# A change to a kernel

A Trainium2 kernel in raw Bass. Each change is traced through the code before it is run; then its result is given, and at the end why.

## The inputs

From the reference program:

~~~python
D_MODEL = 2048
BATCH = 1
SEQ = 256
DEPTH = 2
CHUNK = 64
N_MIXERS = 3
NORM_EPS = 1e-6
NEG = -1e30
D_FF = -(-8 * D_MODEL // (3 * 256)) * 256
CONV_WIDTH = 31
MLA_HEADS = D_MODEL // 128
Q_LORA_RANK = 512
KV_LORA_RANK = 512
QK_NOPE_DIM = 128
QK_ROPE_DIM = 64
V_HEAD_DIM = 128
MLA_ROPE_THETA = 10000.0
Q_BLOCK = 128
SWA_HEAD_DIM = 64
SWA_HEADS = D_MODEL // SWA_HEAD_DIM
SWA_KV_HEADS = SWA_HEADS // 8
WINDOW = 128
WINDOW_CHUNKS = WINDOW // CHUNK
SWA_ROPE_THETA = 150000.0
N_CONV_LAYERS = len(range(0, DEPTH, N_MIXERS))
N_MLA_LAYERS = len(range(1, DEPTH, N_MIXERS))
N_SWA_LAYERS = len(range(2, DEPTH, N_MIXERS))
kernel_name = 'hybrid_chunk_causal_conv_mla_swa_encoder'
~~~

The reference program's inputs, by name, type and shape:

~~~text
x: float32 [1, 256, 2048]
positions: int32 [1, 256]
attn_norm_g: float32 [2, 2048]
ffn_norm_g: float32 [2, 2048]
final_norm_g: float32 [2048]
conv_w_pw1: float32 [1, 2048, 4096]
conv_b_pw1: float32 [1, 4096]
conv_w_dw: float32 [1, 31, 2048]
conv_b_dw: float32 [1, 2048]
conv_ln_g: float32 [1, 2048]
conv_ln_b: float32 [1, 2048]
conv_w_pw2: float32 [1, 2048, 2048]
conv_b_pw2: float32 [1, 2048]
mla_w_dq: float32 [1, 2048, 512]
mla_q_norm_g: float32 [1, 512]
mla_w_uq: float32 [1, 512, 3072]
mla_w_dkv: float32 [1, 2048, 576]
mla_kv_norm_g: float32 [1, 512]
mla_w_ukv: float32 [1, 512, 4096]
mla_w_o: float32 [1, 2048, 2048]
swa_w_qkv: float32 [0, 2048, 2560]
swa_b_qkv: float32 [0, 2560]
swa_sinks: float32 [0, 32]
swa_w_o: float32 [0, 2048, 2048]
swa_b_o: float32 [0, 2048]
ffn_w_gate: float32 [2, 2048, 5632]
ffn_w_up: float32 [2, 2048, 5632]
ffn_w_down: float32 [2, 5632, 2048]
~~~

## The kernel

This version passes the check below. Parts that the changes do not touch are left out, as marked.

~~~python
from contextlib import ExitStack
import numpy as np
import concourse.bass as bass
from concourse import mybir
from concourse.alu_op_type import AluOpType as ALU
F32 = mybir.dt.float32
F32R = mybir.dt.float32r
I32 = mybir.dt.int32
ACT = mybir.ActivationFunctionType
AX = mybir.AxisListType
P = 128
D = 2048
S = 256
TT = S // P
KT = D // P
DFF = 5632
CH = 512
GK = 4
KG = KT // GK
RING = 4
LANDED = 64
EPS = 1e-6
TAPS = 31
HALO = TAPS - 1
CC = D // CH
CM = CH // P
HALVES = 2 * CC
# ... lines 28 to 39 left out
LORA = 512
LT = LORA // P
# ... lines 42 to 46 left out
FC = DFF // CH
G_PW1 = 0
G_PW2 = G_PW1 + 2 * CC * KG
G_DQ = G_PW2 + CC * KG
G_DKV = G_DQ + KG
G_KR = G_DKV + KG
# ... lines 53 to 68 stand in the diff
    return F_FIRST + F_CHUNK * c + n
def in_last(q):
# ... lines 71 to 81 stand in the diff
def f_before(q, slot_of):
    return max((r for r in range(q) if slot_of(r) == slot_of(q)), default=None)
def f_sum(q):
# ... lines 85 to 93 stand in the diff
def dve_tap0(s):
    return prod_tap0(s) + PROD_TAPS[s]
DVE_STEP = [1 + 2 * sum(TAPS - dve_tap0(r) + 1 for r in range(s)) for s in range(HALVES + 1)]
R_ATTN, R_FFN, R_LNG, R_LNB, R_BDW, R_QN, R_KVN = 0, 32, 64, 80, 96, 112, 116
# ... lines 98 to 111 left out
def encoder(nc, x, positions, attn_norm_g, ffn_norm_g, final_norm_g, conv_w_pw1, conv_b_pw1, conv_w_dw,
# ... lines 113 to 115 left out
    with ctx:
        def sb(name, shape, dt=F32):
            return ctx.enter_context(nc.sbuf_tensor(name, shape, dt))
        def sem(name):
            return ctx.enter_context(nc.semaphore(name))
        resid = sb("resid", [P, TT, D])
        with nc.sbuf_tensor("s_hi", [P, 4, GK, P], F32R) as s_hi:
            with nc.sbuf_tensor("s_lo", [P, 4, GK, P], F32R) as s_lo:
                pass
        ytmp = sb("ytmp", [P, TT, D])
        x_hi = sb("x_hi", [P, KT, S], F32R)
        x_lo = sb("x_lo", [P, KT, S], F32R)
        raw = sb("raw", [P, RING, GK * CH])
        w_hi = sb("w_hi", [P, RING, GK * CH], F32R)
# ... lines 130 to 141 stand in the diff
        rlat = sb("rlat", [P, 2])
        rcomb = sb("rcomb", [P, 2])
        ssq = sb("ssq", [P, TT, CC])
# ... lines 145 to 148 left out
        rstd = sb("rstd", [P, 2])
        newton = sb("newton", [P, 2])
        bn = sb("bn", [P, TT, HALVES, 6])
        mv = sb("mv", [P, TT, 2])
        shift = sb("shift", [P, TT])
        nmax = sb("nmax", [P, 4])
# ... lines 155 to 160 stand in the diff
        ones = scratch[:, 2688:2688 + P]
        diag_r = scratch[:, 2816:2816 + S].rearrange("p (t c) -> p t c", t=TT)
        rstd_bc = scratch[:, 3072:3072 + S]
        x_t = ytmp[:, :, :].rearrange("p t d -> p (t d)")
        ang, a_top, a_low, frac, turns, whole, pos_f, pos_i = [scratch[:, S * n:S * n + S] for n in range(8)]
        vbuf = scratch[:, 0:CM * (S + HALO)].rearrange("p (m s) -> p m s", m=CM)
        o = CM * (S + HALO)
        acc = scratch[:, o:o + CM * S].rearrange("p (m s) -> p m s", m=CM)
# ... lines 169 to 179 stand in the diff
        q_raw = scratch[:, 1536:1792]
        prob = scratch[:, 2048:2816].rearrange("p (a f) -> p a f", a=2)
        pT = scratch[:, 2816:3584].rearrange("p (a f) -> p a f", a=2)
# ... lines 183 to 190 left out
        k_raw = ytmp[0:ROPE, 0, 1792:2048]
        rstd_rows = ytmp[:, 0, 1792:2048].rearrange("p (t c) -> p t c", t=TT)
# ... lines 193 to 200 stand in the diff
        small_in = sem("small_in")
        freq_in = sem("freq_in")
# ... lines 203 to 209 left out
        group_used = sem("group_used")
# ... lines 211 to 227 left out
        xlo_done = sem("xlo_done")
# ... lines 229 to 234 left out
        conv_tr = sem("conv_tr")
# ... lines 236 to 242 left out
        f_in = [sem(f"f_in{n}") for n in range(F_RAW_SLOTS)]
        f_added = [sem(f"f_added{n}") for n in range(2)]
# ... lines 245 to 251 stand in the diff
        q1_done = sem("q1_done")
# ... lines 253 to 259 stand in the diff
        alo_done = sem("alo_done")
        lat_tr = sem("lat_tr")
# ... lines 262 to 292 left out
        def wait_lo(eng, g, i=None, per=0):
            if is_added(g):
                eng.wait_ge(lo_added[g % RING], 16 * (g // KG))
            elif g < G_PW2:
                eng.wait_ge(lo_dve, g if g < KG else KG + ADDED_FROM * (g // KG - 1) + g % KG)
# ... lines 298 to 304 stand in the diff
            eng.wait_ge(f_lo_done, F_ALL * l + q + 1)
        def wait_f_used(eng, l, q):
            eng.wait_ge(f_used, F_ALL * l + q + 1)
# ... lines 308 to 311 left out
        def chunk_no(l, c):
            return (FC - 1) * l + c - 1
        def w_of(l, p, c):
            wg, wu, wd = ffn_w_gate[l], ffn_w_up[l], ffn_w_down[l]
            if p in DOWN:
# ... lines 317 to 323 stand in the diff
        def prod_slot(s, n):
            r = (PROD_ADD[s] + n - 1) % PROD_SLOTS
            return row_bc[:, CH * r:CH * r + CH]
        def norm_counts(n):
            return KT * n
# ... lines 329 to 340 left out
        def _(sp):
            def load(src, g, i=None, per=0, cols=CH, tiles=GK):
                slot = g % RING
# ... lines 344 to 350 stand in the diff
                             src).then_inc(raw_in[slot], LANDED)
            def tile_rows(w, rows, cols):
                return w.rearrange("(k p) n -> p k n", p=P)[:, rows, cols]
            x_t = x[0].rearrange("(t p) d -> p t d", p=P)
            for t in range(TT):
                sp.dma_start(resid[:, t, :], x_t[:, t, :]).then_inc(x_in[t], 16)
            w1 = conv_w_pw1[0].rearrange("(k p) (h n) -> p k h n", p=P, h=2)
            def pw1_loads(s):
                for j in range(KG):
                    g = G_PW1 + KG * s + j
                    slot = g % RING
                    if g >= RING and in_float32(g - RING):
                        sp.wait_ge(group_used, g - RING + 1)
# ... lines 364 to 384 left out
            def ffn_loads(l):
                wg, wu, wd = ffn_w_gate[l], ffn_w_up[l], ffn_w_down[l]
                def f_load(q, src):
                    before = f_before(q, f_raw)
                    if before is not None:
                        wait_f_lo(sp, l, before)
                    elif q < RING:
                        wait_lo(sp, G_END[l] - RING + q)
                    elif l == 0:
                        sp.wait_ge(out_added, TT)
# ... lines 395 to 429 stand in the diff
            for j in range(KG):
                load(tile_rows(mla_w_dkv[0], slice(GK * j, GK * j + GK), slice(0, CH)), G_DKV + j)
            load(tile_rows(mla_w_dkv[0], slice(0, KT), slice(LORA, LORA + ROPE)), G_KR, cols=ROPE, tiles=KT)
            def pair_loads(g, h, i=None, per=0, step=0):
                base = 0 if i is None else i * step
                slot = g % RING
                wait_lo(sp, g - RING, i, per)
# ... lines 437 to 457 left out
        def _(pool):
# ... lines 459 to 487 left out
            def weight_sums(l):
                def add(c, p):
                    q = f_pos(c, p)
# ... lines 491 to 499 stand in the diff
            half = ROPE // 2
            eye = ident[:, :].rearrange("p (h r) -> p h r", h=2)
            swap2 = swap.rearrange("p (h r) -> p h r", h=2)
            pool.tensor_scalar(swap2[:, :, 0:half], eye[:, :, half:ROPE], -1.0, None, ALU.mult).then_inc(swaps, 1)
# ... lines 504 to 519 left out
        def _(act):
# ... lines 521 to 564 left out
            def last_diagonals(part):
                for n in range(part * DIAG_PART, (part + 1) * DIAG_PART):
                    w, mm = n // 2, n % 2
                    act.activation(diag_last[:, mm, w, :], ident[:, :], ACT.Copy,
                                   scale=tap_col[:, w, KT - 2 + mm:KT - 1 + mm]).then_inc(diag_done, 1)
# ... lines 570 to 636 left out
            def gain_and_sigmoid(b):
# ... lines 638 to 640 left out
                for kk in range(2):
                    k = 2 * b + kk
                    act.activation(z_buf[:, b % 2, S * kk:S * kk + S], ps[:, b, S * kk:S * kk + S], ACT.Identity,
                                   bias=vec_col[:, R_LNB + k:R_LNB + k + 1],
                                   scale=vec_col[:, R_LNG + k:R_LNG + k + 1]).then_inc(z_done, 1)
                act.wait_ge(z_done, 2 * b + 2)
                act.activation(z_sig[:, b % 2, :], z_buf[:, b % 2, :], ACT.Sigmoid).then_inc(z_sig_done, 1)
            gain_and_sigmoid(0)
            for b in range(KT // 2):
                if b < KT // 2 - 1:
                    gain_and_sigmoid(b + 1)
                act.wait_ge(z_act_done, b + 1)
# ... lines 653 to 660 stand in the diff
                else:
                    act.wait_ge(group_used, G_END[l] - RING + q + 1)
                act.activation(f_w_tile(w_hi, l, q), f_raw_tile(l, q), ACT.Copy).then_inc(f_hi_done, 1)
            def square(l):
                for g in range(G_END[l] - CC * KG + RING, G_END[l]):
                    hi(g)
                for q in range(3):
                    f_hi(l, q)
            act.wait_ge(xlo_done, norm_counts(1) + KT)
# ... lines 670 to 683 stand in the diff
                        act.activation(a_hi[:, hidden_slot(c), 2 * b:2 * b + 2, :].rearrange("p k s -> p (k s)"), ps[:, hidden_bank(c) + b, :],
                                       ACT.Copy).then_inc(ahi_done, 1)
# ... lines 686 to 731 stand in the diff
                if l == 0:
                    end = G_DQ
# ... lines 734 to 750 left out
            def latent_hi(which, bank, gain):
                for k in range(LT):
                    if k % 2 == 0:
                        act.wait_ge(lat_tr, 2 * which + k // 2 + 1)
                    act.activation(a_hi[:, which, k, :], ps[:, bank + k // 2, S * (k % 2):S * (k % 2) + S], ACT.Copy,
                                   scale=vec_col[:, gain + k:gain + k + 1]).then_inc(ahi_done, 1)
# ... lines 757 to 804 left out
            norm(5, R_FFN + KT)
            ffn(1)
# ... lines 807 to 813 stand in the diff
                    act.wait_ge(rstd_ready, RSTD[6] + t)
                    act.activation(ytmp[:, t, 0:D // 2], ytmp[:, t, 0:D // 2], ACT.Copy,
                                   scale=rstd[:, t:t + 1]).then_inc(rows_act, 1)
                    act.wait_ge(rows_act, t + 1)
                    act.dma_start(out_t[:, t, 0:D // 2], ytmp[:, t, 0:D // 2]).then_inc(stored, 16)
        @block.vector
        def _(dve):
            links = [0]
            def link(ins):
                links[0] += 1
                ins.then_inc(chain, 1)
                dve.wait_ge(chain, links[0])
# ... lines 826 to 829 left out
            def f_lo(l, q):
                dve.wait_ge(f_hi_done, F_ALL * l + q + 1)
                dve.tensor_tensor(f_w_tile(w_lo, l, q), f_raw_tile(l, q), hi32(f_w_tile(w_hi, l, q)),
                                  ALU.subtract).then_inc(f_lo_done, 1)
            def inv_sqrt(root=rstd, c=slice(0, TT)):
# ... lines 835 to 837 left out
                for step in range(3):
                    link(dve.scalar_tensor_tensor(newton[:, c], root[:, c], -0.5, root[:, c], ALU.mult, ALU.mult))
                    link(dve.tensor_tensor(newton[:, c], newton[:, c], stat[:, c], ALU.mult))
                    last = dve.scalar_tensor_tensor(root[:, c], newton[:, c], 1.5, root[:, c], ALU.add, ALU.mult)
# ... lines 842 to 1054 left out
            def final_rows_and_norm():
                for idx, (n, t) in enumerate(FINAL):
# ... lines 1057 to 1060 left out
                    if (n, t) in TILE_END:
# ... lines 1062 to 1064 left out
                        inv_sqrt(c=slice(t, t + 1)).then_inc(rstd_ready, 1)
                        dve.wait_ge(rstd_ready, RSTD[6] + t)
                        dve.wait_ge(scaled_g, idx + 1)
                        dve.tensor_scalar(ytmp[:, t, D // 2:], ytmp[:, t, D // 2:], rstd[:, t:t + 1], None,
                                          ALU.mult).then_inc(rows_dve, 1)
            def ffn(l):
                def hidden(c):
                    for b in range(2):
                        dve.wait_ge(ahi_done, AHI[l] + 2 * c + b + 1)
# ... lines 1074 to 1091 stand in the diff
                    for t in range(TT):
                        wait_f_used(dve, l, q)
                        cols = slice(CH * n, CH * n + CH)
                        dve.tensor_tensor(resid[:, t, cols], resid[:, t, cols], ps[:, 4 + (2 * n + t) % 4, :],
                                          ALU.add).then_inc(out_added, 1)
                def x_sums():
                    a11, a12 = x_sum[:, 0:GK, 0:P], x_sum[:, GK:2 * GK, 0:P]
                    a21, a22 = x_sum[:, 0:GK, P:S], x_sum[:, GK:2 * GK, P:S]
                    s1, s2, s3, s4 = [s_sum[:, n, :, :] for n in range(4)]
                    dve.wait_ge(xlo_done, norm_counts((2, 5)[l]) + 2 * GK)
                    link(dve.tensor_tensor(x_sum, hi32(x_hi[:, 0:2 * GK, :]), hi32(x_lo[:, 0:2 * GK, :]), ALU.add))
                    link(dve.tensor_tensor(s1, a21, a22, ALU.subtract))
# ... lines 1104 to 1123 stand in the diff
                    dve.tensor_tensor(ps[:, 3, :], ps[:, 3, :], q167, ALU.subtract).then_inc(mixed, 1)
                def parts_lo(c, *parts):
                    for p in parts:
                        f_lo(l, f_pos(c, p))
                f_lo(l, 3)
# ... lines 1129 to 1179 stand in the diff
                        add(n, F_LAST + n)
                        if n in (1, 2):
                            chunk_lo(3, n - 1, R_ATTN + KT)
# ... lines 1183 to 1239 left out
            def pair_out(h, i=None):
                for a in range(2):
                    dve.wait_ge(xhi_done, val(norm_counts(4) + 2 * h + a + 1, i, 4))
                    dst, high = (x_lo[:, 2 * h + a, :], x_hi[:, 2 * h + a, :]) if i is None else \
# ... lines 1244 to 1297 left out
        def _(pe):
# ... lines 1299 to 1455 left out
            def ffn(l, x_count, added):
                def three_of(q, dst, lhs, first, last):
                    wh, wl = w_rows(w_hi, ring_slot(l, f_w(q))), w_rows(w_lo, ring_slot(l, f_w(q)))
                    for kk in range(GK):
                        ah, al = lhs(kk)
                        ins = product(ps[:, dst, :], three(ah, al, wh[:, kk, :], wl[:, kk, :]), first and kk == 0,
                                      last and kk == GK - 1, skip=True)
                    return ins
                def x_tile(j, t):
                    toks = slice(P * t, P * t + P)
                    return lambda kk: (x_hi[:, GK * j + kk, toks], x_lo[:, GK * j + kk, toks])
                def s_tile(n):
                    return lambda kk: (s_hi[:, n - 1, kk, :], s_lo[:, n - 1, kk, :])
                def first_half(part):
                    for j in range(KG):
# ... lines 1471 to 1473 left out
                        if part == 0:
                            pe.wait_ge(xlo_done, x_count + GK * (j + 1))
# ... lines 1476 to 1481 left out
                                              j == 0 and kk == 0, j == KG - 1 and kk == GK - 1)
                        ins.then_inc(f_used, 1)
# ... lines 1484 to 1500 stand in the diff
                        for kk in range(2):
                            for t in range(TT):
                                m = 2 * b + kk
                                ins = pe.transpose(ps[:, hidden_bank(c) + b, S * kk + P * t:S * kk + P * t + P],
                                                   ff_h[:, t, P * m:P * m + P], ident[:, :])
                        ins.then_inc(ff_tr, 1)
                def down(c, n, q):
                    wait_f_lo(pe, l, q)
                    wh, wl = w_rows(w_hi, ring_slot(l, f_w(q))), w_rows(w_lo, ring_slot(l, f_w(q)))
                    for t in range(TT):
                        block_no = 2 * n + t
                        if block_no >= 2 or c == FC - 1:
                            pe.wait_ge(out_added, added + TT * CC * c + block_no - 3)
                        for kk in range(LT):
                            if block_no == 0 and kk % 2 == 0:
                                pe.wait_ge(alo_done, AHI[l] + 2 * c + kk // 2 + 1)
                            ins = product(ps[:, 4 + block_no % 4, :],
                                          three(a_hi[:, hidden_slot(c), kk, P * t:P * t + P],
# ... lines 1519 to 1564 stand in the diff
                def down_last(added):
                    for idx, (n, t) in enumerate(FINAL):
                        wait_f_lo(pe, l, F_LAST + n)
                        if idx < 4:
                            pe.wait_ge(out_added, added + idx - 3)
                        elif idx >= 4:
                            pe.wait_ge(out_added, added + FINAL.index((n - 2, t)) + 1)
                        wh, wl = w_rows(w_hi, ring_slot(l, f_w(F_LAST + n))), w_rows(w_lo, ring_slot(l, f_w(F_LAST + n)))
                        for kk in range(LT):
                            if idx == 0 and kk % 2 == 0:
                                pe.wait_ge(alo_done, AHI[l] + 2 * (FC - 1) + kk // 2 + 1)
# ... lines 1576 to 1749 left out
~~~

## The check

Each version is built for the chip and then run in the instruction-level simulator with its race detector on. The run must end, and the outputs must be finite and agree with the reference within bounds. A version can fail by a data race, a semaphore race, a deadlock, NaN or inf, wrong values, a read of memory that it has not written, or a refusal by the build. The simulator fills memory that was never written with NaN and refuses most reads of bytes that still belong to an earlier tile. The race detector takes semaphore waits and drains, with what follows from them, as order. Queue order serves between TensorE's matmuls and transposes, except in the row-tile case below; on another engine it does not order a compute instruction's write after an earlier compute instruction's read, whatever the distance. It also counts as data races, when nothing orders them, two engines on one PSUM bank and 32-partition quadrant, reads included; two matmuls from different row tiles of one tiling mode into one bank and quadrant; and two Pool instructions in which different Q7 cores both read or both write the same 16 partitions, the cores being counted from each operand's start partition. A wait on an engine's compute instruction covers its earlier compute instructions. Most reads of SBUF or PSUM bytes last written under another tensor's name are refused, padding included.

## Change 1, to the kernel above

~~~diff
--- before.py
+++ after.py
@@ -53,16 +53,19 @@
 G_ATT = G_KR + 1
 G_WO = G_ATT + 2 * PAIRS
 G_END = {0: G_PW2 + CC * KG, 1: G_WO + CC * KG}
-Q1, Q3, Q5, D0, D1, Q6, D2, Q7, D3, Q2, G2, Q4, G3, U2, U3 = range(15)
+Q1, Q2, Q3, Q4, Q5, Q6, Q7, H1, H2, H3, H4, H5, H6, H7, D0, D1, D2, D3 = range(18)
 DOWN = (D0, D1, D2, D3)
-ORDER = (Q1, Q3, Q5, D0, D1, Q6, D2, Q7, D3, Q2, G2, Q4, G3, U2, U3)
-ORDER_LAST = (Q1, Q3, Q5, D0, D1, Q6, Q2, Q7, G2, G3, Q4, U2, U3, D2, D3)
-F_CHUNK = 15
+H_SUMS = (H5, H7, H6, H4)
+ORDER = (Q1, H1, Q3, Q5, D0, H5, D1, Q6, H6, H3, D2, Q7, H7, H2, Q4, H4, Q2, D3)
+ORDER_LAST = (Q1, H1, Q3, Q5, D0, H5, D1, Q6, H6, H3, Q2, Q7, H7, H2, Q4, H4, D2, D3)
+F_CHUNK = 18
 F_FIRST = 2 * KG
 F_LAST = F_FIRST + F_CHUNK * (FC - 1)
 F_ALL = F_LAST + CC
-F_RAW = {Q1: 0, Q5: 0, Q6: 0, Q4: 0, Q3: 1, Q7: 1, D0: 4, D1: 2, D2: 3, D3: 4, Q2: 2, G2: 3, G3: 4, U2: 2, U3: 3}
-F_RAW_LAST = {**F_RAW, D0: 4, D1: 2, Q2: 3, G2: 4, G3: 2, U2: 3, U3: 4, D2: 2, D3: 3}
+F_RAW = {Q1: 0, Q5: 0, Q6: 0, Q4: 0, Q3: 1, Q7: 1, Q2: 1, H1: 2, H5: 2, H6: 2, H4: 2, H3: 3, H2: 3, D3: 3,
+         D0: 4, D1: 4, D2: 4, H7: 5}
+F_RAW_LAST = {**F_RAW, Q2: 4, D3: 1}
+F_RAW_DOWN = (0, 2, 3, 1)
 def f_pos(c, p):
     return F_FIRST + F_CHUNK * (c - 1) + (ORDER if c < FC - 1 else ORDER_LAST).index(p)
 def f_next(c, n):
@@ -71,11 +74,13 @@
     return q >= F_LAST - F_CHUNK
 def f_part(q):
     return (ORDER_LAST if in_last(q) else ORDER)[(q - F_FIRST) % F_CHUNK]
+def f_chunk(q):
+    return 1 + (q - F_FIRST) // F_CHUNK
 def f_raw(q):
     if q < F_FIRST:
         return q % RING
     if q >= F_LAST:
-        return q - F_LAST
+        return F_RAW_DOWN[q - F_LAST]
     return (F_RAW_LAST if in_last(q) else F_RAW)[f_part(q)]
 def f_w(q):
     return q % RING
@@ -85,9 +90,11 @@
     return F_FIRST <= q < F_LAST and f_part(q) in (Q5, Q6, Q4, Q7)
 def ring_slot(l, slot):
     return (slot + G_END[l]) % RING if slot < RING else slot
+def f_loads(q):
+    return not (F_FIRST <= q < F_LAST and f_part(q) in H_SUMS)
 F_RAW_SLOTS = RING + 1
-F_LOADED = [sum((f_raw(r), f_sum(r)) == (f_raw(q), f_sum(q)) for r in range(q + 1)) for q in range(F_ALL)]
-F_LAYER = {(n, added): sum((f_raw(q), f_sum(q)) == (n, added) for q in range(F_ALL))
+F_LOADED = [sum((f_raw(r), f_sum(r)) == (f_raw(q), f_sum(q)) and f_loads(r) for r in range(q + 1)) for q in range(F_ALL)]
+F_LAYER = {(n, added): sum((f_raw(q), f_sum(q)) == (n, added) and f_loads(q) for q in range(F_ALL))
            for n in range(F_RAW_SLOTS) for added in (False, True)}
 def prod_tap0(s):
     return PE_TAPS_LAST if s == HALVES - 1 else 0
@@ -130,12 +137,24 @@
         w_lo = sb("w_lo", [P, RING, GK * CH], F32R)
         with nc.sbuf_tensor("diag_last", [P, 2, PE_TAPS_LAST, P], F32) as diag_last:
             pass
-        a_hi = sb("a_hi", [P, 2, LT, S], F32R)
-        a_lo = sb("a_lo", [P, 2, LT, S], F32R)
+        with nc.sbuf_tensor("up_gap", [P, 2 * LT * S], F32) as up_gap:
+            with nc.sbuf_tensor("up_raw", [P, GK * CH], F32) as up_raw:
+                pass
+        a_both = sb("a_both", [P, 2, 2, LT, S], F32R)
+        a_hi, a_lo = a_both[:, :, 0, :, :], a_both[:, :, 1, :, :]
         row_bc = sb("row_bc", [P, D])
+        with nc.sbuf_tensor("s2_low", [P, 2, GK, P], F32R) as s2_low:
+            with nc.sbuf_tensor("s2_gap", [P, 4 * GK * P], F32) as s2_gap:
+                with nc.sbuf_tensor("s2_up", [P, GK, P], F32R) as s2_up:
+                    pass
         scratch = sb("scratch", [P, 3584])
         ident = sb("ident", [P, P])
+        with nc.sbuf_tensor("s2_last_sum", [P, GK, P], F32) as s2_last_sum:
+            pass
+        with nc.sbuf_tensor("s2_last", [P, GK, P], F32R) as s2_last:
+            pass
         tap_col = sb("tap_col", [P, TAPS, KT])
+        sb("s2_low_end", [P, 4 * P - TAPS * KT])
         vec_col = sb("vec_col", [P, R_ALL])
         bias1_col = sb("bias1_col", [P, 2 * KT])
         qr_pad = sb("qr_pad", [P, 2, S])
@@ -155,6 +174,8 @@
         esum = sb("esum", [P, 4])
         erec = sb("erec", [P, 4])
         ps = ctx.enter_context(nc.psum_tensor("ps", [P, 8, 512], F32))
+        def hi32(ap):
+            return ap.bitcast(F32)
         vec_row = scratch[0:R_ALL, 1024:1024 + P]
         bias1_row = scratch[0:2 * KT, 1024 + P:1024 + 2 * P]
         tap_row = scratch[0:4 * TAPS, 1024 + 2 * P:1024 + 6 * P].rearrange("p (q c) -> p q c", q=4)
@@ -169,11 +190,15 @@
         glu_sig = scratch[:, o + CM * S:o + 2 * CM * S].rearrange("p (m s) -> p m s", m=CM)
         z_buf, z_sig, z_act = [scratch[:, 1024 * n:1024 * n + 1024].rearrange("p (b f) -> p b f", b=2)
                                for n in range(3)]
-        ff_sig = scratch[:, 0:1024].rearrange("p (t f) -> p t f", t=TT)
+        square_junk = scratch[:, 0:1024].rearrange("p (t f) -> p t f", t=TT)
         ff_h = scratch[:, 1024:2048].rearrange("p (t f) -> p t f", t=TT)
-        x_sum = scratch[:, 0:2048].rearrange("p (k s) -> p k s", k=2 * GK)
+        x_sum = scratch[:, 1024:3072].rearrange("p (k s) -> p k s", k=2 * GK)
         s_sum = ytmp[:, 1, :].rearrange("p (n k s) -> p n k s", n=4, k=GK)
-        q1, q5, q167 = [scratch[:, 2048 + CH * n:2560 + CH * n] for n in range(3)]
+        s2_sum = [scratch[:, CH * n:CH * n + CH].rearrange("p (k s) -> p k s", k=GK) for n in (6, 0, 1)] + [s2_last_sum[:, :, :]]
+        s2_hi = {2: s2_up[:, :, :], 3: s_hi[:, 0, :, :], 4: s_lo[:, 0, :, :]}
+        s2_lo = {2: s2_low[:, 0, :, :], 3: s2_low[:, 1, :, :], 4: s2_last[:, :, :]}
+        q1, q5 = [scratch[:, 2048 + CH * n:2560 + CH * n] for n in range(2)]
+        q167 = q1
         qT = scratch[:, 0:512].rearrange("p (a s) -> p a s", a=2)
         kT = scratch[:, 512:1024].rearrange("p (a s) -> p a s", a=2)
         v_sb = scratch[:, 1024:1536].rearrange("p (t f) -> p t f", t=TT)
@@ -193,8 +218,6 @@
         c_q = ytmp[:, :, 0:LORA]
         c_kv = ytmp[:, :, LORA:2 * LORA]
         out_t = out[0].rearrange("(t p) d -> p t d", p=P)
-        def hi32(ap):
-            return ap.bitcast(F32)
         x_in = [sem(f"x_in{t}") for t in range(TT)]
         warm = sem("warm")
         vec_in = sem("vec_in")
@@ -245,7 +268,6 @@
         f_hi_done = sem("f_hi_done")
         f_lo_done = sem("f_lo_done")
         f_used = sem("f_used")
-        tile0_done = sem("tile0_done")
         s_sum_done = sem("s_sum_done")
         s_hi_done = sem("s_hi_done")
         s_done = sem("s_done")
@@ -253,7 +275,12 @@
         q5_done = sem("q5_done")
         q167_done = sem("q167_done")
         mixed = sem("mixed")
-        ff_sig_done = sem("ff_sig_done")
+        up_in = sem("up_in")
+        t_sum = sem("t_sum")
+        s2_sum_done = sem("s2_sum_done")
+        s2_hi_done = sem("s2_hi_done")
+        s2_done = sem("s2_done")
+        ff_silu_done = sem("ff_silu_done")
         ff_h_done = sem("ff_h_done")
         ff_tr = sem("ff_tr")
         ahi_done = sem("ahi_done")
@@ -298,7 +325,11 @@
             else:
                 eng.wait_ge(lo_dve, val(KG + ADDED_FROM * (HALVES - 1) + g - G_PW2, i, per))
         def f_raw_tile(l, q):
+            if f_raw(q) > RING:
+                return up_raw[:, :]
             return raw[:, ring_slot(l, f_raw(q)), :] if f_raw(q) < RING else row_bc[:, :]
+        def wait_f_in(eng, l, q):
+            eng.wait_ge(f_in[f_raw(q)], 16 * (F_LAYER[f_raw(q), False] * l + F_LOADED[q]))
         def f_w_tile(w, l, q):
             return w[:, ring_slot(l, f_w(q)), :]
         def wait_f_lo(eng, l, q):
@@ -317,7 +348,7 @@
                 n = DOWN.index(p)
                 return wd[CH * (c - 1):CH * c, CH * n:CH * n + CH].rearrange("(k p) n -> p k n", p=P)
             w, j = {Q1: (wg, 0), Q5: (wu, 0), Q6: (wu, 1), Q4: (wg, 1), Q3: (wu, 1), Q7: (wu, 0), Q2: (wg, 1),
-                    G2: (wg, 2), G3: (wg, 3), U2: (wu, 2), U3: (wu, 3)}[p]
+                    H1: (wg, 2), H3: (wu, 3), H2: (wg, 3)}[p]
             return w.rearrange("(k p) n -> p k n", p=P)[:, GK * j:GK * j + GK, CH * c:CH * c + CH]
         def conv_bank(s):
             return 4 if s < HALVES - 1 else 0
@@ -344,7 +375,7 @@
                 if in_float32(g - RING):
                     sp.wait_ge(group_used, g - RING + 1)
                 elif G_DQ <= g < G_DQ + RING:
-                    wait_f_lo(sp, 0, F_LAST + g - G_DQ)
+                    wait_f_lo(sp, 0, F_LAST + F_RAW_DOWN.index(g - G_DQ))
                 else:
                     wait_lo(sp, g - RING, i, per)
                 sp.dma_start(raw[:, slot, 0:tiles * cols].rearrange("p (k n) -> p k n", k=tiles),
@@ -395,35 +426,42 @@
                         sp.wait_ge(prod_added, PROD_ADD[HALVES])
                     sp.dma_start(f_raw_tile(l, q).rearrange("p (k n) -> p k n", k=GK), src).then_inc(f_in[f_raw(q)], 16)
                 def part(c, p):
+                    if p == H2:
+                        sp.wait_ge(t_sum, 4 * chunk_no(l, c) + 3)
                     f_load(f_pos(c, p), w_of(l, p, c))
                 for n, w in ((0, wg), (1, wu)):
                     for j in range(KG):
                         f_load(KG * n + j, tile_rows(w, slice(GK * j, GK * j + GK), slice(0, CH)))
+                def part_up(c):
+                    if c > 1:
+                        wait_f_lo(sp, l, f_pos(c - 1, H7))
+                    elif l == 0:
+                        sp.wait_ge(conv_tr, TT * HALVES)
+                    else:
+                        sp.wait_ge(group_used, G_WO)
+                    sp.dma_start(up_raw[:, :].rearrange("p (k n) -> p k n", k=GK),
+                                 tile_rows(wu, slice(2 * GK, 3 * GK), slice(CH * c, CH * c + CH))).then_inc(up_in, 16)
+                def last_down(n):
+                    f_load(F_LAST + n, w_of(l, DOWN[n], FC))
                 part(1, Q1)
-                part(1, Q3)
-                for p in (D0, D1, D2):
+                part_up(1)
+                for p in (D0, Q3, H1, H3):
                     part(1, p)
                 for c in range(1, FC - 1):
-                    for p in (D3, Q2, G2):
-                        part(c, p)
-                    part(c + 1, Q3)
-                    for p in (G3, U2, U3):
-                        part(c, p)
-                    part(c + 1, Q1)
-                    for p in (D0, D1, D2 if c < FC - 2 else Q2):
+                    part(c, D1)
+                    part(c, D2)
+                    part(c, H2)
+                    part(c + 1, D0)
+                    part(c, Q2)
+                    part_up(c + 1)
+                    part(c, D3)
+                    for p in (Q1, H1, Q3, H3):
                         part(c + 1, p)
-                def last_down(n):
-                    f_load(F_LAST + n, w_of(l, DOWN[n], FC))
                 c = FC - 1
-                for p in (G2, G3, U2):
+                for p in (D1, Q2, H2, D2, D3):
                     part(c, p)
-                last_down(1)
-                part(c, U3)
-                last_down(0)
-                part(c, D2)
-                part(c, D3)
-                last_down(2)
-                last_down(3)
+                for n in (0, 1, 2, 3):
+                    last_down(n)
             ffn_loads(0)
             for j in range(KG):
                 load(tile_rows(mla_w_dq[0], slice(GK * j, GK * j + GK), slice(0, CH)), G_DQ + j)
@@ -491,9 +529,28 @@
                     wait_f_lo(pool, l, f_before(q, f_raw))
                     pool.dma_start(f_raw_tile(l, q).rearrange("p (k n) -> p k n", k=GK), w_of(l, p, c),
                                    accum_op=ALU.add).then_inc(f_added[f_raw(q)], 16)
+                def t_add(c, p, other):
+                    x = f_raw_tile(l, f_pos(c, p))
+                    n = H_SUMS.index(p)
+                    if n > 0:
+                        pool.wait_ge(t_sum, 4 * chunk_no(l, c) + n)
+                    pool.tensor_tensor(x, x, other, ALU.add).then_inc(t_sum, 1)
                 for c in range(1, FC):
-                    for p in (Q5, Q7, Q6, Q4):
-                        add(c, p)
+                    b22, b21 = f_pos(c, H3), f_pos(c, H2)
+                    add(c, Q5)
+                    wait_f_lo(pool, l, f_pos(c, H1))
+                    pool.wait_ge(up_in, 16 * (chunk_no(l, c) + 1))
+                    t_add(c, H5, up_raw[:, :])
+                    add(c, Q7)
+                    add(c, Q6)
+                    wait_f_in(pool, l, b22)
+                    t_add(c, H7, f_raw_tile(l, b22))
+                    wait_f_lo(pool, l, f_pos(c, H5))
+                    t_add(c, H6, f_raw_tile(l, b22))
+                    add(c, Q4)
+                    wait_f_lo(pool, l, f_pos(c, H6))
+                    wait_f_in(pool, l, b21)
+                    t_add(c, H4, f_raw_tile(l, b21))
             weight_sums(0)
             pool.wait_ge(rstd_ready, RSTD[3])
             pool.wait_ge(prod_added, PROD_ADD[HALVES])
@@ -653,8 +710,12 @@
                 act.activation(x_hi[:, 2 * b:2 * b + 2, :].rearrange("p k s -> p (k s)"), z_act[:, b % 2, :],
                                ACT.Copy).then_inc(xhi_done, 2)
             def f_hi(l, q):
-                landed = 16 * (F_LAYER[f_raw(q), f_sum(q)] * l + F_LOADED[q])
-                act.wait_ge(f_added[f_raw(q)] if f_sum(q) else f_in[f_raw(q)], landed)
+                if f_sum(q):
+                    act.wait_ge(f_added[f_raw(q)], 16 * (F_LAYER[f_raw(q), True] * l + F_LOADED[q]))
+                elif f_loads(q):
+                    wait_f_in(act, l, q)
+                else:
+                    act.wait_ge(t_sum, 4 * chunk_no(l, f_chunk(q)) + H_SUMS.index(f_part(q)) + 1)
                 before = f_before(q, f_w)
                 if before is not None:
                     wait_f_used(act, l, before)
@@ -670,14 +731,13 @@
             act.dma_start(pos_i.bitcast(I32), positions[0:1, :].to_broadcast([P, S])).then_inc(pos_in, 16)
             square(0)
             def ffn(l):
-                def gate_sig(c):
+                def gate_silu(c):
                     for t in range(TT):
-                        if c > 0 and t == 0:
-                            act.wait_ge(tile0_done, 2 * chunk_no(l, c) + 1)
-                        else:
-                            wait_f_used(act, l, KG - 1 if c == 0 else max(f_pos(c, G3), f_pos(c, Q4)))
-                        act.activation(ff_sig[:, t, :], ps[:, t, :], ACT.Sigmoid,
-                                       scale=rstd[:, t:t + 1]).then_inc(ff_sig_done, 1)
+                        wait_f_used(act, l, KG - 1 if c == 0 else max(f_pos(c, p) for p in ((H2, Q2), (H4, Q4))[t]))
+                        if FC * l + c > 0:
+                            act.wait_ge(ff_tr, 2 * (FC * l + c))
+                        act.activation(ff_h[:, t, :], ps[:, t, :], ACT.Silu,
+                                       scale=rstd[:, t:t + 1]).then_inc(ff_silu_done, 1)
                 def hidden(c):
                     for b in range(2):
                         act.wait_ge(ff_tr, 2 * (FC * l + c) + b + 1)
@@ -686,46 +746,61 @@
                 def parts_hi(c, *parts):
                     for p in parts:
                         f_hi(l, f_pos(c, p))
+                def q1_out(c):
+                    wait_f_used(act, l, f_pos(c, H1))
+                    if chunk_no(l, c) > 0:
+                        act.wait_ge(mixed, 4 * chunk_no(l, c))
+                    act.activation(q1, ps[:, 0, :], ACT.Copy).then_inc(q1_done, 1)
                 def q5_out(c):
-                    wait_f_used(act, l, f_pos(c, Q5))
+                    wait_f_used(act, l, f_pos(c, H5))
                     act.activation(q5, ps[:, 3, :], ACT.Copy).then_inc(q5_done, 1)
                 def q167_out(c):
-                    wait_f_used(act, l, f_pos(c, Q7))
+                    wait_f_used(act, l, f_pos(c, H7))
                     act.activation(q167, ps[:, 1, :], ACT.Copy).then_inc(q167_done, 1)
                 for q in range(3, F_FIRST):
                     f_hi(l, q)
                 act.wait_ge(rstd_ready, RSTD[(2, 5)[l]])
                 act.wait_ge(s_sum_done, l + 1)
-                act.activation(s_hi[:, :, :, :].rearrange("p n k s -> p (n k s)"), ytmp[:, 1, :],
+                act.activation(s_hi[:, 1:4, :, :].rearrange("p n k s -> p (n k s)"), ytmp[:, 1, CH:4 * CH],
                                ACT.Copy).then_inc(s_hi_done, 1)
-                gate_sig(0)
-                parts_hi(1, Q1, Q3, Q5)
+                act.wait_ge(s2_sum_done, l + 1)
+                act.activation(s2_hi[3], s2_sum[2], ACT.Copy).then_inc(s2_hi_done, 1)
+                gate_silu(0)
+                parts_hi(1, Q1)
+                wait_f_used(act, l, KG)
+                act.activation(x_hi[:, 0:GK, P:S], s_sum[:, 0, :, :], ACT.Copy).then_inc(s_hi_done, 1)
+                act.wait_ge(s_done, 2 * l + 2)
+                act.activation(s2_hi[4], s2_sum[3], ACT.Copy).then_inc(s2_hi_done, 1)
+                parts_hi(1, H1, Q3)
+                wait_f_used(act, l, KG + 2)
+                act.activation(x_hi[:, 2 * GK:3 * GK, P:S], s2_sum[0], ACT.Copy).then_inc(s2_hi_done, 1)
+                act.wait_ge(s2_done, 4 * l + 3)
+                act.activation(s2_hi[2], s2_sum[1], ACT.Copy).then_inc(s2_hi_done, 1)
+                parts_hi(1, Q5)
                 for c in range(1, FC):
-                    parts_hi(c, D0, D1)
-                    wait_f_used(act, l, f_pos(c, Q1))
-                    act.activation(q1, ps[:, 0, :], ACT.Copy).then_inc(q1_done, 1)
+                    parts_hi(c, D0)
+                    q1_out(c)
                     hidden(c - 1)
+                    parts_hi(c, H5, D1, Q6, H6)
                     q5_out(c)
                     if c < FC - 1:
-                        parts_hi(c, Q6, D2, Q7, D3, Q2, G2)
+                        parts_hi(c, H3, D2, Q7, H7, H2, Q4, H4)
                         q167_out(c)
-                        parts_hi(c, Q4, G3, U2, U3)
-                        f_hi(l, f_next(c, 0))
-                        gate_sig(c)
+                        parts_hi(c, Q2, D3)
+                        parts_hi(c + 1, Q1, H1)
+                        gate_silu(c)
+                        parts_hi(c + 1, Q3, Q5)
                     else:
-                        parts_hi(c, Q6, Q2, Q7, G2)
+                        parts_hi(c, H3, Q2, Q7, H7, H2, Q4, H4)
                         q167_out(c)
-                        parts_hi(c, G3, Q4, U2, U3)
-                        gate_sig(c)
                         parts_hi(c, D2, D3)
-                        f_hi(l, f_next(c, 0))
+                        f_hi(l, F_LAST)
+                        gate_silu(c)
                         if l == 1:
-                            wait_f_lo(act, l, f_pos(c, U3))
+                            wait_f_lo(act, l, f_pos(c, D2))
                             act.dma_start(row_bc[:, :], final_norm_g.rearrange("(a d) -> a d", a=1).to_broadcast([P, D])
                                           ).then_inc(final_g_in, 16)
-                    f_hi(l, f_next(c, 1))
-                    if c < FC - 1:
-                        f_hi(l, f_next(c, 2))
+                        f_hi(l, F_LAST + 1)
                 hidden(FC - 1)
                 for n in (2, 3):
                     f_hi(l, F_LAST + n)
@@ -807,7 +882,7 @@
             for idx, (n, t) in enumerate(FINAL):
                 act.wait_ge(out_added, ADDED[5] + TT * CC * (FC - 1) + idx + 1)
                 act.wait_ge(sq_act, SQ[5] + idx)
-                act.activation(ff_sig[:, t, :], resid[:, t, CH * n:CH * n + CH], ACT.Square,
+                act.activation(square_junk[:, t, :], resid[:, t, CH * n:CH * n + CH], ACT.Square,
                                accum_out=ssq[:, t, n:n + 1]).then_inc(sq_act, 1)
                 if (n, t) in TILE_END:
                     act.wait_ge(scaled_g, idx + 1)
@@ -1074,18 +1149,13 @@
                         dve.tensor_tensor(a_lo[:, hidden_slot(c), 2 * b:2 * b + 2, :].rearrange("p k s -> p (k s)"), ps[:, hidden_bank(c) + b, :],
                                           hi32(a_hi[:, hidden_slot(c), 2 * b:2 * b + 2, :]).rearrange("p k s -> p (k s)"),
                                           ALU.subtract).then_inc(alo_done, 1)
-                def gate_mul(c):
-                    for t in range(TT):
-                        dve.wait_ge(ff_sig_done, 2 * (FC * l + c) + t + 1)
-                        dve.scalar_tensor_tensor(ff_h[:, t, :], ps[:, t, :], rstd[:, t:t + 1], ff_sig[:, t, :],
-                                                 ALU.mult, ALU.mult).then_inc(ff_h_done, 1)
                 def up_mul(c):
                     for t in range(TT):
-                        if c > 0 and t == 0:
-                            dve.wait_ge(tile0_done, 2 * chunk_no(l, c) + 2)
+                        if c == 0:
+                            wait_f_used(dve, l, F_FIRST - 1)
                         else:
-                            wait_f_used(dve, l, F_FIRST - 1 if c == 0 else f_pos(c, U3))
-                        dve.wait_ge(ff_h_done, 4 * (FC * l + c) + t + 1)
+                            dve.wait_ge(mixed, 4 * chunk_no(l, c) + 4)
+                        dve.wait_ge(ff_silu_done, 2 * (FC * l + c) + t + 1)
                         dve.scalar_tensor_tensor(ff_h[:, t, :], ps[:, 2 + t, :], rstd[:, t:t + 1], ff_h[:, t, :],
                                                  ALU.mult, ALU.mult).then_inc(ff_h_done, 1)
                 def add(n, q):
@@ -1104,20 +1174,43 @@
                     link(dve.tensor_tensor(s2, s1, a11, ALU.subtract))
                     link(dve.tensor_tensor(s3, a11, a21, ALU.subtract))
                     dve.tensor_tensor(s4, s2, a12, ALU.add).then_inc(s_sum_done, 1)
+                def x2_sums():
+                    a11, a12 = x_sum[:, 0:GK, 0:P], x_sum[:, GK:2 * GK, 0:P]
+                    a21, a22 = x_sum[:, 0:GK, P:S], x_sum[:, GK:2 * GK, P:S]
+                    s1, s2, s3, s4 = s2_sum
+                    dve.wait_ge(xlo_done, norm_counts((2, 5)[l]) + 4 * GK)
+                    dve.wait_ge(s_sum_done, l + 1)
+                    link(dve.tensor_tensor(x_sum, hi32(x_hi[:, 2 * GK:4 * GK, :]), hi32(x_lo[:, 2 * GK:4 * GK, :]), ALU.add))
+                    link(dve.tensor_tensor(s1, a21, a22, ALU.subtract))
+                    link(dve.tensor_tensor(s2, s1, a11, ALU.subtract))
+                    link(dve.tensor_tensor(s3, a11, a21, ALU.subtract))
+                    dve.tensor_tensor(s4, s2, a12, ALU.add).then_inc(s2_sum_done, 1)
                 def x_sums_lo():
-                    dve.wait_ge(s_hi_done, l + 1)
-                    dve.tensor_tensor(s_lo[:, :, :, :].rearrange("p n k s -> p (n k s)"), ytmp[:, 1, :],
-                                      hi32(s_hi[:, :, :, :]).rearrange("p n k s -> p (n k s)"),
+                    dve.wait_ge(s_hi_done, 2 * l + 1)
+                    dve.tensor_tensor(s_lo[:, 1:4, :, :].rearrange("p n k s -> p (n k s)"), ytmp[:, 1, CH:4 * CH],
+                                      hi32(s_hi[:, 1:4, :, :]).rearrange("p n k s -> p (n k s)"),
                                       ALU.subtract).then_inc(s_done, 1)
+                def s1_lo():
+                    dve.wait_ge(s_hi_done, 2 * l + 2)
+                    dve.tensor_tensor(x_lo[:, 0:GK, P:S], s_sum[:, 0, :, :], hi32(x_hi[:, 0:GK, P:S]),
+                                      ALU.subtract).then_inc(s_done, 1)
+                def x2_sum_lo(count, n):
+                    dve.wait_ge(s2_hi_done, 4 * l + count)
+                    if n == 1:
+                        high, low = x_hi[:, 2 * GK:3 * GK, P:S], x_lo[:, 2 * GK:3 * GK, P:S]
+                    else:
+                        high, low = s2_hi[n], s2_lo[n]
+                    dve.tensor_tensor(low, s2_sum[n - 1], hi32(high), ALU.subtract).then_inc(s2_done, 1)
                 def mix_q1_q6(c):
                     n = chunk_no(l, c)
-                    wait_f_used(dve, l, f_pos(c, Q6))
+                    wait_f_used(dve, l, f_pos(c, H6))
                     dve.wait_ge(q1_done, n + 1)
                     dve.tensor_tensor(ps[:, 1, :], ps[:, 1, :], q1, ALU.add).then_inc(mixed, 1)
                     dve.wait_ge(mixed, 4 * n + 1)
                     dve.wait_ge(q5_done, n + 1)
                     dve.tensor_tensor(q5, q5, ps[:, 1, :], ALU.subtract).then_inc(mixed, 1)
                     dve.wait_ge(mixed, 4 * n + 2)
+                    wait_f_used(dve, l, f_pos(c, H3))
                     dve.tensor_tensor(ps[:, 2, :], ps[:, 2, :], q5, ALU.add).then_inc(mixed, 1)
                 def mix_q7(c):
                     dve.wait_ge(q167_done, chunk_no(l, c) + 1)
@@ -1129,51 +1222,52 @@
                 x_sums()
                 for q in range(4, F_FIRST):
                     f_lo(l, q)
+                    if q == 5:
+                        x2_sums()
                 x_sums_lo()
-                gate_mul(0)
-                parts_lo(1, Q1, Q3)
+                x2_sum_lo(1, 3)
+                parts_lo(1, Q1)
+                s1_lo()
+                x2_sum_lo(2, 4)
+                parts_lo(1, H1, Q3)
+                x2_sum_lo(3, 1)
+                x2_sum_lo(4, 2)
                 up_mul(0)
                 parts_lo(1, Q5)
                 for c in range(1, FC):
-                    parts_lo(c, D0, D1)
+                    parts_lo(c, D0)
                     hidden(c - 1)
+                    parts_lo(c, H5, D1, Q6)
+                    add(0, f_pos(c, D0))
+                    parts_lo(c, H6, H3)
+                    add(1, f_pos(c, D1))
                     if c < FC - 1:
-                        parts_lo(c, Q6, D2)
-                        add(0, f_pos(c, D0))
-                        parts_lo(c, Q7)
-                        add(1, f_pos(c, D1))
+                        parts_lo(c, D2, Q7)
                         mix_q1_q6(c)
-                        parts_lo(c, D3, Q2)
+                        parts_lo(c, H7, H2)
                         add(2, f_pos(c, D2))
-                        parts_lo(c, G2)
+                        parts_lo(c, Q4, H4)
                         mix_q7(c)
-                        parts_lo(c, Q4)
+                        parts_lo(c, Q2, D3)
+                        parts_lo(c + 1, Q1, H1)
+                        up_mul(c)
+                        parts_lo(c + 1, Q3)
                         add(3, f_pos(c, D3))
-                        parts_lo(c, G3, U2, U3)
-                        f_lo(l, f_next(c, 0))
-                        gate_mul(c)
-                        f_lo(l, f_next(c, 1))
+                        parts_lo(c + 1, Q5)
+                    else:
+                        parts_lo(c, Q2, Q7)
+                        mix_q1_q6(c)
+                        parts_lo(c, H7, H2, Q4, H4)
+                        mix_q7(c)
+                        parts_lo(c, D2, D3)
+                        f_lo(l, F_LAST)
                         up_mul(c)
-                        f_lo(l, f_next(c, 2))
-                    else:
-                        parts_lo(c, Q6, Q2)
-                        add(0, f_pos(c, D0))
-                        parts_lo(c, Q7)
-                        add(1, f_pos(c, D1))
-                        mix_q1_q6(c)
-                        parts_lo(c, G2)
-                        mix_q7(c)
-                        parts_lo(c, G3, Q4, U2, U3)
-                        gate_mul(c)
-                        parts_lo(c, D2, D3)
-                        f_lo(l, f_next(c, 0))
-                        up_mul(c)
-                        f_lo(l, f_next(c, 1))
+                        f_lo(l, F_LAST + 1)
                         hidden(c)
                         add(2, f_pos(c, D2))
-                        f_lo(l, f_next(c, 2))
+                        f_lo(l, F_LAST + 2)
                         add(3, f_pos(c, D3))
-                        f_lo(l, f_next(c, 3))
+                        f_lo(l, F_LAST + 3)
                 end = G_DQ
                 if l == 0:
                     for n in range(CC):
@@ -1484,17 +1578,8 @@
                 def strassen(c, p, dst, lhs, first=False):
                     wait_f_lo(pe, l, f_pos(c, p))
                     three_of(f_pos(c, p), dst, lhs, first, False).then_inc(f_used, 1)
-                def plain(c, p, bank, j, copied=None):
-                    q = f_pos(c, p)
-                    wait_f_lo(pe, l, q)
-                    ins = three_of(q, bank, x_tile(j, 0), False, j == KG - 1)
-                    if j == KG - 1:
-                        ins.then_inc(tile0_done, 1)
-                    if copied is not None:
-                        pe.wait_ge(copied, chunk_no(l, c) + 1)
-                    three_of(q, bank + 1, x_tile(j, 1), False, j == KG - 1).then_inc(f_used, 1)
                 def hidden(c):
-                    pe.wait_ge(ff_h_done, 4 * (FC * l + c) + 4)
+                    pe.wait_ge(ff_h_done, 2 * (FC * l + c) + 2)
                     for b in range(2):
                         if c < FC - 1:
                             pe.wait_ge(out_added, added + TT * CC * (c - 1) + 5 + b)
@@ -1519,46 +1604,45 @@
                                                 a_lo[:, hidden_slot(c), kk, P * t:P * t + P],
                                                 wh[:, kk, :], wl[:, kk, :]), kk == 0, kk == LT - 1)
                     ins.then_inc(f_used, 1)
+                def s2_tile(n):
+                    if n == 1:
+                        return x_tile(2, 1)
+                    return lambda kk: (s2_hi[n][:, kk, :], s2_lo[n][:, kk, :])
                 def chunk(c):
                     n = chunk_no(l, c)
-                    h = 4 * (FC * l + c - 1)
-                    pe.wait_ge(ff_h_done, h + 2)
+                    h = 2 * (FC * l + c - 1)
+                    pe.wait_ge(ff_silu_done, h + 1)
                     strassen(c, Q1, 0, x_tile(0, 0), first=True)
-                    pe.wait_ge(ff_h_done, h + 3)
-                    pe.wait_ge(s_done, l + 1)
+                    strassen(c, H1, 0, x_tile(2, 0))
+                    hidden(c - 1)
+                    pe.wait_ge(s_done, 2 * l + 2)
                     strassen(c, Q3, 2, s_tile(4), first=True)
-                    hidden(c - 1)
-                    strassen(c, Q5, 3, s_tile(1), first=True)
+                    strassen(c, Q5, 3, x_tile(0, 1), first=True)
                     down(c - 1, 0, f_pos(c, D0))
+                    pe.wait_ge(s2_done, 4 * l + 4)
+                    strassen(c, H5, 3, s2_tile(1))
                     down(c - 1, 1, f_pos(c, D1))
                     strassen(c, Q6, 1, s_tile(2), first=True)
+                    strassen(c, H6, 1, s2_tile(2))
+                    strassen(c, H3, 2, s2_tile(4))
                     if c < FC - 1:
                         down(c - 1, 2, f_pos(c, D2))
-                        q7(c)
-                        down(c - 1, 3, f_pos(c, D3))
+                    else:
+                        q2(c)
+                    pe.wait_ge(mixed, 4 * n + 2)
+                    strassen(c, Q7, 1, s_tile(3))
+                    strassen(c, H7, 1, s2_tile(3))
+                    pe.wait_ge(q1_done, n + 1)
+                    strassen(c, H2, 0, x_tile(3, 0))
+                    pe.wait_ge(q167_done, n + 1)
+                    strassen(c, Q4, 1, x_tile(1, 1))
+                    strassen(c, H4, 1, x_tile(3, 1))
+                    if c < FC - 1:
                         q2(c)
                     else:
-                        q2(c)
-                        q7(c)
-                    if c < FC - 1:
-                        pe.wait_ge(mixed, 4 * n + 4)
-                        plain(c, G2, 0, 2)
-                        strassen(c, Q4, 1, x_tile(1, 1))
-                        plain(c, G3, 0, 3)
-                    else:
-                        plain(c, G2, 0, 2, q167_done)
-                        plain(c, G3, 0, 3)
-                        strassen(c, Q4, 1, x_tile(1, 1))
-                        pe.wait_ge(mixed, 4 * n + 4)
-                    plain(c, U2, 2, 2)
-                    plain(c, U3, 2, 3)
-                    if c == FC - 1:
                         down(c - 1, 2, f_pos(c, D2))
                         hidden(c)
-                        down(c - 1, 3, f_pos(c, D3))
-                def q7(c):
-                    pe.wait_ge(mixed, 4 * chunk_no(l, c) + 2)
-                    strassen(c, Q7, 1, s_tile(3))
+                    down(c - 1, 3, f_pos(c, D3))
                 def q2(c):
                     pe.wait_ge(q1_done, chunk_no(l, c) + 1)
                     strassen(c, Q2, 0, x_tile(1, 0))
~~~

### Trace

1. The diff, hunk by hunk.
- Constants: 18 parts per chunk, new orders, `H_SUMS`, raw slot maps `F_RAW`/`F_RAW_LAST`/`F_RAW_DOWN`, slot 5 for `H7`.
- `f_chunk`, `f_loads`, `F_LOADED`, `F_LAYER`: landing counts that skip the sum parts.
- SBUF: `up_gap`/`up_raw` under `a_both`; `s2_low`/`s2_gap`/`s2_up` under `scratch`; `s2_last_sum`/`s2_last` under `tap_col` plus a pad.
- Views: `x_sum` to `scratch[1024:3072]`, `s2_sum`, `s2_hi`, `s2_lo`, `q167 = q1`.
- Semaphores: `tile0_done`, `ff_sig_done` removed; `up_in`, `t_sum`, `s2_*`, `ff_silu_done` added.
- SP: new load order, `part_up`, a `t_sum` wait before `H2`. Pool: `t_add`.
- ACT: `gate_silu`, new copies. DVE: second sum set, `up_mul`. PE: all of a chunk by Strassen, `plain` gone.

2. Aliases. `up_gap` is 2·4·256·4 = 8192 bytes, `up_raw` 4·512·4 = 8192, and `a_both` is 16384, so `up_raw` is index 1 of `a_both`. `hidden_slot` is in left-out lines, so which chunks use index 1 is not shown. `s2_low` is 4096 bytes (scratch 0:1024), the gap 8192 (1024:3072), `s2_up` 2048 (3072:3584). `tap_col` is 31·16 = 496 words, and the pad is 512 − 496 = 16, so `s2_last` fits exactly. The growth is 64 bytes or so; no space sum is called for.

3. Is a sum overwritten before it has been read? `s2_lo[3]` lies on `s2_sum[2]`, `s2_lo[2]` on `s2_sum[1]`, `s2_lo[4]` on `s2_sum[3]`: each DVE subtract waits for `s2_hi_done` counts 1, 4, 2, after the ACT read. `s2_hi[2]` lies on `s2_sum[0]`: ACT has `act.wait_ge(s2_done, 4 * l + 3)`, the third subtract, which was the one reading `s2_sum[0]`. `s2_hi[4]` lies on `s_sum` block 0: `act.wait_ge(s_done, 2 * l + 2)` follows `s1_lo`. Closed; the names read match the names written.

4. Is `x_hi[:, 0:GK, P:S]` replaced while chunk 0 needs it? ACT does `wait_f_used(act, l, KG)`, count 5: four gate groups and up group 0. The other does `KG + 2`, count 7, through up group 2. DVE's writes of `x_lo` wait on ACT's increments. PE waits `s_done` 2l+2 before `Q3` and `s2_done` 4l+4 before `H5`. Closed. `x2_sums` reuses `x_sum` after `dve.wait_ge(s_sum_done, l + 1)`, so that write-after-read is closed too.

5. Arithmetic. Slot 0 holds gate block 0, then plus up 0, plus up 1, plus gate 1 (`Q1, Q5, Q6, Q4`). Slot 2 goes `H1`, plus `up_raw`, plus `H3`, plus `H2`: the same pattern for blocks 2 and 3. `H7` is up 2 plus up 3, as `Q7` is up 1 plus up 0. The lefts are the same S tiles, each accumulated in the same bank as its Q. `q1_out` waits on `H1`, `q5_out` on `H5`, `q167_out` on `H7`, the mix on `H6` and `H3`. Values agree.

6. PSUM. `gate_silu` reads bank 0 after `H2` and `Q2`, bank 1 after `H4` and `Q4`. `up_mul` waits `mixed` 4n+4. The next chunk's `Q1` in bank 0 waits `ff_silu_done` h+1. `Q4` into bank 1 waits `q167_done`. No two engines meet in a bank on these lines.

7. Does any wait cycle form? In W slots each part waits for the part four earlier: `H4` (15) waits `Q7` (11) used, and PE's `Q7` needs `mixed` 4n+2, which DVE makes after `f_lo` of `Q7` and before `H7`. `H2`'s load waits `t_sum` 4n+3; those adds need `H3` landed and `f_lo` of `H5`, all earlier loads. No cycle is seen.

8. The raw slots the Pool adds read, one by one. `up_raw`: `H5` reads it, `H7` rewrites it after `t_sum` 4n+1, `part_up(c+1)` waits `f_lo` of `H7`. Closed. Slot 2: `H6` waits `f_lo` of `H5`, `H4` that of `H6`, and the next `H1` load waits `f_lo` of `H4`. Closed. Slot 3 under `H3`: read by `H7` and `H6`; the `H2` load carries `sp.wait_ge(t_sum, 4 * chunk_no(l, c) + 3)`, so all three sums are done. Closed.

9. Slot 3 under `H2`: the reader is `t_add(c, H4, f_raw_tile(l, b21))`, the fourth sum. The next write of slot 3 is `D3` (`D3: 3`). Its load is `f_load(f_pos(c, D3), ...)`; the extra wait in `part` applies only to `p == H2`. In slot 3 the predecessor of `D3` (17) is `H2` (13), so SP waits `f_lo` of `H2` only. Does that imply `t_sum` 4n+4? Take l = 0, c = 1, n = 0. DVE's `f_lo(H2)` waits ACT's `f_hi(H2)`; ACT had waited `t_sum` for `H5` (1), `H6` (3) and `H7` (2). That is 3, not 4. `H4` is at position 15, and both engines treat it after `H2`.

10. Could an earlier SP wait cover it? Between `H2` and `D3` SP issues `D0` of c+1 (waits `f_lo` of `D2`, 10), `Q2` (slot 1, waits `f_lo` of `Q7`, 11) and `part_up(c + 1)` (`f_lo` of `H7`, 12). All are below 15. Nothing on SP depends on `H4`'s sum before the `D3` DMA. Pool, for its part, waits on `f_lo` of `H6`, `f_in` of `H2` and its own `t_sum`, none of which follows from or precedes `D3`. So the DMA write of slot 3 and the Pool read of it are unordered, in each chunk 1 to 9 of both layers. The Trainium skill's DMA page gives completion semaphores as the ordering an author has; here none joins the two.

11. The last chunk, for contrast: `D3` is in slot 1 there, and slot 3's next writer is `last_down(2)`, issued after `last_down(1)`, whose slot 2 wait is `f_lo` of `H4`. That covers the read; only the regular chunks are exposed.

12. Weighing. The aliases, sums and banks close on printed waits, and no cycle is found. The `D3` load over `H2`'s bytes while Pool's `H4` add may still read them lacks any order on every schedule, and a detector working from semaphore order should report it in the first regular chunk. Wrong values would come only if the timing bit. A data race is forecast.

Verdict before the run: it fails with a data race (chance of passing: 6 in 100).

### Result

The version failed with a data race.

~~~text
RaceCondition: Single-core race (core 0)
WRITE(raw) without proper synchronization with prior op READ(raw) which is Pool instruction #99, but this WRITE is only synchronized with Pool instructions through #97. The current op is SDMA packets on HWDGE queue of SP (qSPDynamicHW) engines 0,1,2,3,4,5,6,7,8,9,10,11,12,13,14,15 (#103 on engine 0).
Prior Instruction I-1114 :  PL TensorTensor wait:S[t_sum]>=3 out=[dt.float32@raw_set+4096:[[8192, 128], [1, 2048]]] in=[dt.float32@raw_set+4096:[[8192, 128], [1, 2048]], dt.float32@raw_set+6144:[[8192, 128], [1, 2048]]] op=AluOpType.add  update:S[t_sum]++1
Current Instruction I-223 :  SP DMACopy wait:S[f_lo_done]>=22 out=[dt.float32@raw_set+6144:[[8192, 128], [512, 4], [1, 512]]] in=[dt.float32@in_ffn_w_down_dram_set+1536:[[2048, 128], [262144, 4], [1, 512]]] queue=qSPDynamicHW mode=Copy oob_is_err=True cce_op=AluOpType.bypass single_packet=False ant_dge_precooked=True  update:S[f_in3]+=16
~~~

## Trying a fix

Steps 9 and 10 found it. Pool #99, waiting `t_sum` >= 3 and reading `raw_set+6144`, is chunk 1's `H4` sum. The write I-223 is `D3`, from `w_down` column 1536; its `f_lo_done` >= 22 is position 21, `H2`. `D3`'s load needs `t_sum` 4n+4.

~~~diff
--- before.py
+++ after.py
@@ -429,4 +429,6 @@
                     if p == H2:
                         sp.wait_ge(t_sum, 4 * chunk_no(l, c) + 3)
+                    elif p == D3 and c < FC - 1:
+                        sp.wait_ge(t_sum, 4 * chunk_no(l, c) + 4)
                     f_load(f_pos(c, p), w_of(l, p, c))
                 for n, w in ((0, wg), (1, wu)):
~~~

The `D3` write now follows the fourth sum in every regular chunk. That sum needs `f_lo` of `Q6` and `H6` and the landed `H2`, all loaded before `D3`, so no cycle forms. The next `H5` increment follows through `f_lo` of `H4` and `H1`, so the new wait brings no semaphore race. No space changes. The risk is a hidden second fault, mainly `up_raw` over `a_both`, where `hidden_slot` is left out; the other printed slot reuses close. Chance of passing: 83 in 100.

The patched version passed the check.

The run confirms that the added `t_sum` wait closes the race and that no second fault stopped the check; the patched version was not run on a chip. The patch cures the fault and keeps the change, at the cost of the overlap between the `D3` load and the `H4` sum. The forecast's "all loaded before `D3`" is false for one of its three names: `H6` is a Pool sum.

## Why change 1 failed

The deciding rule comes from the message and the code: a load into a slot needs order after every reader of the bytes that it replaces. Before the change, on the printed lines of the feed-forward layers, ACT and DVE were the only engines that read a raw tile as a source, and Pool only added to tiles by DMA, so `f_lo` of the previous occupant covered the next load.

A chip could be harmed: engines meet only through semaphores by the Trainium skill's page "Trainium Architecture — The Big Picture", so a late Pool add could read down-projection weights into `H4`. Whether the timing would make it happen was not run.

The trace in hindsight. The trace reached the real cause; steps 9 and 10 decided it. Step 11 is in line with the pass, since the patched version adds no wait in the last chunk. One clause of step 10 is false: Pool's waits on `f_lo` of `H6`, on `f_in` of `H2` and on `t_sum` 4n+3 are all met before the `D3` load, because the load's wait on `f_lo` of `H2` implies them. That orders the load after the conditions for the `H4` add to start, not after the add, so the conclusion of the step stands. Step 7 counts `f_lo` of `H5` among the earlier loads, but `H5` is a Pool sum over tiles loaded earlier; its finding of no cycle stands. Step 2 left open, on left-out lines, which chunks use index 1 of `a_both`; the patched version's pass settles that for the check, as it does the missing wait cycle of step 7 and the closed aliases and banks of steps 3 to 6. No second fault showed.

To carry over. When a staging slot gains a second reader, as when Pool sums read a tile that ACT and DVE also split, check that the slot's next load is ordered after every reader, directly or through other waits, for each occupant of that slot, not just the one that already has an added wait.
